# A change to a kernel

A Trainium2 kernel in Tile. Each change is traced through the code before it is run; then its result is given, and at the end why.

## The inputs

From the reference program:

~~~python
D_MODEL = 1024
BATCH = 1
SEQ = 512
DEPTH = 2
GRID_W = 64
CTX_LEN = 256
EPS = 1e-6
N_BRANCH = 4
BRANCH_W = D_MODEL // 2
CHUNK = GRID_W
CONV_W = 4
CONV_LEFT = 2
RG_W = BRANCH_W
RG_BLOCKS = 8
RG_BW = RG_W // RG_BLOCKS
RG_C = 8.0
GLA_H = 4
GLA_DK = BRANCH_W // (2 * GLA_H)
GLA_DV = BRANCH_W // GLA_H
GLA_RANK = 16
GLA_GATE_NORM = 16.0
HG_H = 4
HG_DK = 128
HG_DV = BRANCH_W // HG_H
ML_H = 4
ML_DK = BRANCH_W // ML_H
ML_DV = BRANCH_W // ML_H
N_GROUPS = 4
EXPERTS_PER_GROUP = 4
N_EXPERTS = N_GROUPS * EXPERTS_PER_GROUP
TOP_K = 2
D_EXPERT = D_MODEL // 2
MOE_BLOCK = 128
IN_WIDTH = sum(w for _, w in IN_PARTS)
kernel_name = 'hybrid_bidir_recurrent_hmoe_dit'
~~~

The reference program's inputs, by name, type and shape:

~~~text
x: float32 [1, 512, 1024]
c: float32 [1, 1024]
ctx: float32 [1, 256, 1024]
c_ctx: float32 [1024]
ada_w: float32 [2, 1024, 6144]
ada_b: float32 [2, 6144]
norm_mix_g: float32 [2, 1024]
norm_ffn_g: float32 [2, 1024]
w_in: float32 [2, 1024, 7216]
rg_conv_w: float32 [2, 4, 512]
rg_conv_b: float32 [2, 512]
rg_gate_w: float32 [2, 2, 2, 8, 64, 64]
rg_gate_b: float32 [2, 2, 2, 512]
rg_lambda: float32 [2, 2, 512]
gla_w_lr: float32 [2, 2, 16, 256]
gla_b_lr: float32 [2, 2, 256]
gla_norm_g: float32 [2, 128]
hgrn_lb_logits: float32 [2, 2, 512]
hgrn_norm_g: float32 [2, 128]
ml_conv_w: float32 [2, 4, 1024]
ml_conv_b: float32 [2, 1024]
ml_gate_b: float32 [2, 2, 2, 4]
ml_norm_g: float32 [2, 128]
w_branch: float32 [2, 4, 512, 1024]
w_merge: float32 [2, 1024, 4096]
b_merge: float32 [2, 4096]
w_out: float32 [2, 1024, 1024]
moe_w_group: float32 [2, 1024, 4]
moe_b_group: float32 [2, 4]
moe_w_expert: float32 [2, 1024, 16]
moe_b_expert: float32 [2, 16]
moe_w1: float32 [2, 16, 1024, 512]
moe_w3: float32 [2, 16, 1024, 512]
moe_w2: float32 [2, 16, 512, 1024]
final_norm_g: float32 [1024]
~~~

## The kernel

This version passes the check below. Parts that the changes do not touch are left out, as marked.

~~~python
from contextlib import ExitStack
import concourse.bass as bass
import concourse.tile as tile
from concourse import mybir
F32 = mybir.dt.float32
R32 = mybir.dt.float32r
BF16 = mybir.dt.bfloat16
I32 = mybir.dt.int32
AF = mybir.ActivationFunctionType
A = mybir.AluOpType
AX = mybir.AxisListType
PSUM = bass.MemoryType.PSUM
DRAM = bass.MemoryType.DRAM
ET = mybir.EngineType
D = 1024
KD = 8
NCTX = 256
NLAT = 512
TOK = NCTX + NLAT
NCH = TOK // 128
EPS = 1e-6
NE = 16
DE = 512
TW = 784
WT = 1024
OFF = {}
_o = 0
for _n, _w in (("rg_x", 512), ("rg_y", 512), ("gla_q", 256), ("gla_k", 256), ("gla_v", 512),
               ("gla_g", 512), ("gla_lr", 32), ("hg_q", 512), ("hg_i", 512), ("hg_f", 1024),
               ("hg_g", 512), ("ml_q", 512), ("ml_k", 512), ("ml_v", 512), ("ml_o", 512),
               ("ml_if", 16)):
    OFF[_n] = _o
    _o += _w
PACK = (("norm_mix_g", 8), ("rg_conv_w", 16), ("rg_conv_b", 4), ("rg_gate_b", 16), ("rg_lambda", 8),
        ("gla_b_lr", 4), ("gla_norm_g", 1), ("hgrn_norm_g", 1), ("ml_norm_g", 1), ("ml_conv_w", 32),
        ("ml_conv_b", 8), ("norm_ffn_g", 8))
PIN = (14, 0)
SLOTS = ((9, 10, 11, 0, 1, 2, 3, 4, 5, 6, 7, 8), (9, 10, 11, 6, 7, 8, 0, 1, 2, 3, 4, 5))
DPOS = 7
LA = (2, 1)
FILL = ((2, 4, 0, 0, 0, 0, 0), (2, 0, 0, 0, 0, 0, 0))
EU = ((0, 1, 1, 1), (1, 2, 2, 0))
ASPL = (0, 3)
class Carve:
    def __init__(self, k):
        self.k, self.cur, self.off = k, None, TW
    def tile(self, shape, dt=F32, name="", tag=None, bufs=1):
        n = 1
        for d in shape[1:]:
            n *= d
        w = n if dt != BF16 else (n + 1) // 2
        if self.off + w > TW:
            self.cur, self.off = self.k.t(), 0
        v = self.cur[: shape[0], self.off : self.off + w]
        self.off += w
        if dt != F32:
            v = v.bitcast(dt)[:, :n]
        if len(shape) == 3:
            v = v.rearrange("p (a b) -> p a b", b=shape[2])
        elif len(shape) == 4:
            v = v.rearrange("p (a b c) -> p a b c", b=shape[2], c=shape[3])
        return v
class Kern:
    def __init__(self, tc, ctx, ins, out):
        self.tc = tc
        self.nc = tc.nc
        self.ins = ins
        self.out = out
        self.ctx = ctx
        nc = self.nc
        self.V, self.S, self.G, self.T = nc.vector, nc.scalar, nc.gpsimd, nc.tensor
        self.cst = ctx.enter_context(tc.tile_pool(name="cst", bufs=1))
        self.wp = ctx.enter_context(tc.tile_pool(name="wp", bufs=1))
        self.dr = ctx.enter_context(tc.tile_pool(name="dr", bufs=1, space=DRAM))
        self.ps = ctx.enter_context(tc.tile_pool(name="ps", bufs=1, space=PSUM))
        self.n = 0
    def nm(self, s):
        self.n += 1
        return f"{s}{self.n}"
    def psum(self, tag):
        bufs = {"mm": 4, "sc": 2, "oo": 2}[tag]
        return self.ps.tile([128, 512], F32, name=self.nm(tag), tag=tag, bufs=bufs)
    def ct(self, shape, dt=F32, name="c"):
        return self.cst.tile(shape, dt, name=self.nm(name))
    def t(self, dt=F32):
        return self.mx.tile([128, TW], dt, name=self.nm("t"), tag="t", bufs=self.t_bufs)
    def tt(self):
        return self.t()[:, :TOK]
    def b24(self, dt=F32):
        return self.bp.tile([128, 8 * TOK], dt, name=self.nm("b"), tag="b24", bufs=3)
    def act(self, out, in_, func, scale=1.0, bias=0.0):
        if isinstance(bias, float) and bias not in (0.0, 1.0):
            bias = self.bias_col(bias)[: out.shape[0]]
        return self.S.activation(out, in_, func, bias=bias, scale=scale)
    def bias_col(self, v):
        if v not in self.bcols:
            c = self.ct([128, 1], name="bc")
            self.G.memset(c, v)
            self.bcols[v] = c
        return self.bcols[v]
    def consts(self):
        G, V = self.G, self.V
        self.bcols = {}
        self.ident = self.ct([128, 128], name="id")
        G.memset(self.ident, 1.0)
        G.affine_select(self.ident, self.ident, [[1, 128]], A.is_equal, 0.0, base=0, channel_multiplier=-1)
        ji = self.ct([128, 128], I32, name="ji")
        jj = self.ct([128, 128], I32, name="jj")
        G.iota(ji, [[1, 128]], base=0, channel_multiplier=0)
        G.iota(jj, [[0, 128]], base=0, channel_multiplier=1)
        V.tensor_tensor(ji, ji, jj, A.bitwise_xor)
        tmp = jj.bitcast(F32)
        self.lvl = {}
        for b in (8, 16, 32, 64):
            m = self.ct([128, 128], name="lv")
            V.tensor_scalar(m, ji, float(b), None, A.is_ge)
            V.tensor_scalar(tmp, ji, float(2 * b), None, A.is_lt)
            V.tensor_tensor(m, m, tmp, A.mult)
            self.lvl[b] = m.bitcast(I32)
        self.dgm = {}
        for b in (8, 16):
            for d in (0, 1):
                m = self.ct([128, 128], name="dg")
                V.tensor_scalar(m, ji, float(b), None, A.is_lt)
                s = 1 if d == 0 else -1
                G.affine_select(m, m, [[s, 128]], A.is_ge, 0.0, base=0, channel_multiplier=-s)
                self.dgm[b, d] = m
        self.big = []
        for d in (0, 1):
            m = self.ct([128, 128], name="bg")
            G.memset(m, 0.0)
            s = 1 if d == 0 else -1
            G.affine_select(m, m, [[s, 128]], A.is_ge, 1e30, base=0, channel_multiplier=-s)
            self.big.append(m)
        self.mk = self.ct([128, TOK + 1], name="mk")
        G.memset(self.mk, 1.0)
        G.memset(self.mk[:, 0 : TOK : 128], 0.0)
        G.memset(self.mk[:, TOK : TOK + 1], 0.0)
        self.seld = []
        for d in (0, 1):
            m = self.ct([8, 1], name="sd")
            G.memset(m, 1.0)
            s = -1 if d == 0 else 1
            G.affine_select(m, m, [[0, 1]], A.is_ge, 0.0, base=3 if d == 0 else -4, channel_multiplier=s)
            self.seld.append(m)
    def params(self, l):
        ins, G, V, T = self.ins, self.G, self.V, self.T
        rows = self.ct([128, 128], name="prow")
        P = {}
        r = 0
        for name, n in PACK:
            src = ins[name][l]
            if name in ("rg_gate_b",):
                src = src.rearrange("a b (t q) -> (a b t) q", q=128)
            elif len(src.shape) == 2:
                src = src.rearrange("a (t q) -> (a t) q", q=128)
            else:
                src = src.rearrange("(t q) -> t q", q=128)
            G.dma_start(rows[r : r + n, :], src)
            P[name] = (r, n)
            r += n
        if l == 1:
            for dd in (0, 1):
                G.dma_start(rows[r : r + 8, :], ins["hgrn_lb_logits"][dd].rearrange("a (t q) -> (a t) q", q=128))
                P["lb", dd] = (r, 8)
                r += 8
        cols = self.ct([128, 128 + 32], name="pcol")
        pt = self.psum("mm")
        T.transpose(pt[:, :r], rows[:r, :], self.ident[:r, :r])
        V.tensor_copy(cols[:, :r], pt[:, :r])
        rb = (self.mt() if l else self.wt())[:32, :128]
        G.dma_start(rb, ins["b_merge"][l].rearrange("(t q) -> t q", q=128))
        pt2 = self.psum("mm")
        T.transpose(pt2[:, :32], rb, self.ident[:32, :32])
        V.tensor_scalar(cols[:, 128:160], pt2[:, :32], 0.5, None, A.mult)
        P = {k: cols[:, a : a + n] for k, (a, n) in P.items()}
        P["hb_merge"] = cols[:, 128:160]
        return P
    def params2(self, l, P):
        ins, G, V = self.ins, self.G, self.V
        x = self.ct([128, 64], name="pext")
        P["hgate_b"] = x[:, 0:16]
        V.tensor_scalar(x[:, 0:16], P["rg_gate_b"], 0.5, None, A.mult)
        lam = P["rg_lambda"]
        w = self.ct([128, 5, 8], name="plam")
        V.tensor_scalar(w[:, 0], lam, -1.0, 0.0, A.mult, A.max)
        V.tensor_scalar(w[:, 1], lam, -1.0, None, A.mult)
        V.tensor_tensor(w[:, 1], w[:, 1], lam, A.min)
        self.act(w[:, 1], w[:, 1], AF.Exp)
        V.tensor_scalar(w[:, 2], w[:, 1], 2.0, None, A.add)
        V.reciprocal(w[:, 2], w[:, 2])
        V.tensor_tensor(w[:, 1], w[:, 1], w[:, 2], A.mult)
        V.tensor_tensor(w[:, 2], w[:, 1], w[:, 1], A.mult)
        V.memset(w[:, 3], 1.0 / 17.0)
        for c in (15, 13, 11, 9, 7, 5, 3, 1):
            V.tensor_tensor(w[:, 3], w[:, 3], w[:, 2], A.mult)
            V.tensor_scalar(w[:, 3], w[:, 3], 1.0 / c, None, A.add)
        V.tensor_tensor(w[:, 3], w[:, 3], w[:, 1], A.mult)
        V.scalar_tensor_tensor(w[:, 4], w[:, 3], 2.0, w[:, 0], A.mult, A.add)
        P["p4sp"] = x[:, 16:24]
        V.tensor_scalar(x[:, 16:24], w[:, 4], 4.0, None, A.mult)
        P["m4sp"] = x[:, 24:32]
        V.tensor_scalar(x[:, 24:32], w[:, 4], -4.0, None, A.mult)
        P["ngla_b"] = x[:, 32:36]
        V.tensor_scalar(x[:, 32:36], P["gla_b_lr"], -1.0, None, A.mult)
        for i, k in enumerate(("gla_norm_g", "hgrn_norm_g", "ml_norm_g")):
            P["h" + k] = x[:, 36 + i : 37 + i]
            V.tensor_scalar(P["h" + k], P[k], 0.5, None, A.mult)
        if l == 1:
            z = x[:, 40:48]
            V.tensor_tensor(z, P["lb", 1], P["lb", 0], A.subtract)
            self.act(z, z, AF.Exp)
            V.tensor_scalar(z, z, 1.0, None, A.add)
            V.reciprocal(z, z)
            P["hk"] = x[:, 48:56]
            V.tensor_scalar(x[:, 48:56], z, 0.5, None, A.mult)
            P["nhk"] = x[:, 56:64]
            V.tensor_scalar(x[:, 56:64], z, -0.5, None, A.mult)
        dq = self.nc.sync if l else G
        mg = self.ct([8, 4], name="mlg")
        gb = ins["ml_gate_b"][l]
        with self.nc.allow_non_contiguous_dma(reason="sixteen gate biases"):
            for d in (0, 1):
                dq.dma_start(mg[4 * d : 4 * d + 4, 0:1], gb[d, 0].unsqueeze(1))
                dq.dma_start(mg[4 * d : 4 * d + 4, 1:2], gb[d, 1].unsqueeze(1))
        G.tensor_scalar(mg[:, 2:3], mg[:, 1:2], -1.0, None, A.mult)
        P["mlg"] = mg
        mb = self.ct([128, 20], name="moeb")
        dq.dma_start(mb[:, 0:4], ins["moe_b_group"][l].unsqueeze(0).to_broadcast([128, 4]))
        dq.dma_start(mb[:, 4:20], ins["moe_b_expert"][l].unsqueeze(0).to_broadcast([128, 16]))
        P["moeb"] = mb
    def rsqrt(self, pool, x, n, scale):
        V = self.V
        w = pool.tile([128, 3, 24], F32, name=self.nm("rs"), tag="rs", bufs=3)
        a, y, z = w[:, 0, :n], w[:, 1, :n], w[:, 2, :n]
        V.tensor_scalar(a, x, scale, EPS, A.mult, A.add)
        V.tensor_scalar(y.bitcast(I32), a.bitcast(I32), 1, None, A.logical_shift_right)
        V.tensor_scalar(y.bitcast(I32), y.bitcast(I32), -1.0, float(0x5F3759DF), A.mult, A.add)
        for _ in range(3):
            V.scalar_tensor_tensor(z, y, -0.5, y, A.mult, A.mult)
            V.tensor_tensor(z, z, a, A.mult)
            V.scalar_tensor_tensor(y, z, 1.5, y, A.add, A.mult)
        return y
    def wt(self, dt=F32):
        return self.wp.tile([128, WT], dt, name=self.nm("w"), tag="w", bufs=9)
    def split(self, raw, eng=None, tile=None):
        n = raw.shape[1]
        tile = tile or (lambda: self.wt(R32))
        h = tile()[:, :n]
        lo = tile()[:, :n]
        self.S.copy(h, raw)
        (eng or self.V).tensor_tensor(lo, raw, h.bitcast(F32), A.subtract)
        return h, lo
    def wload(self, src, kt, nc_, eng=None):
        raw = self.wt()[:, : kt * nc_]
        (eng or self.nc.sync).dma_start(raw.rearrange("p (k n) -> p k n", n=nc_), src.rearrange("(k p) n -> p k n", p=128))
        h, lo = self.split(raw)
        return h.rearrange("p (k n) -> p k n", n=nc_), lo.rearrange("p (k n) -> p k n", n=nc_)
    def chunks(self, l):
        return ((0, 256), (256, 512)) if l == 0 else ((256, 512),)
    def proj(self, w, toks, kt=KD, x=None, M=128, c0=0):
        wh, wl = w
        xh, xl = x or self.u
        outs = [self.psum("mm")[:M, :n] for _, n in toks]
        for k in range(kt):
            for i, (a, b) in enumerate(((wh, xh), (wh, xl), (wl, xh))):
                for o, (t0, n) in zip(outs, toks):
                    self.T.matmul(o, a[:, k, c0 : c0 + M], b[:, k, t0 : t0 + n],
                                  start=(k == 0 and i == 0), stop=(k == kt - 1 and i == 2))
        return outs
    ALL = ((0, 256), (256, 512))
    def win(self, l, col, n=128):
        return self.ins["w_in"][l][:, col : col + n]
# ... lines 274 to 286 left out
    def evac(self, dst, outs, toks, func=AF.Copy, scale=1.0, bias=0.0, t0=0):
        for o, (a, n) in zip(outs, toks):
            self.act(dst[:, a - t0 : a - t0 + n], o, func, scale=scale, bias=bias)
    def ada_init(self, pool):
        T, V = self.T, self.V
        rows = pool.tile([24, 128], F32, name="crow")
# ... lines 293 to 297 left out
        s = pool.tile([128, 16], F32, name="cs")
        th = pool.tile([128, 16], F32, name="cth")
        ng = pool.tile([128, KD], F32, name="ng")
# ... lines 301 to 306 left out
        z = pool.tile([128, KD, 34], F32, name="ccz")
# ... lines 308 to 315 left out
        self.mod = [self.dr.tile([2, 6 * D], F32, name=f"mod{l}") for l in (0, 1)]
    def ada(self, n, P, split=None):
        for l, g in self.jobs[:n]:
            b = self.wp.tile([2, 512], F32, name=self.nm("ab"), tag="ab", bufs=3)
            self.G.dma_start(b, self.ins["ada_b"][l][g * 512 : g * 512 + 512].unsqueeze(0).to_broadcast([2, 512]))
            self.ada_mm(l, g, b, *((split, range(8), 1) if split else (self.wt, ())))
            self.ada_flush()
            self.pend = (l, P[l], g, b)
        del self.jobs[:n]
    def ada_flush(self):
        if self.pend:
            self.ada_tail(*self.pend)
        self.pend = None
    def ada_mm(self, l, g, b, tile, parts, kw=2):
        T, V = self.T, self.V
# ... lines 331 to 347 left out
    def ada_tail(self, l, P, g, b):
# ... lines 349 to 362 left out
        if part == 4:
            gr = self.wp.tile([2, 512], F32, name=self.nm("ab"), tag="ab", bufs=3)
# ... lines 365 to 368 left out
    def modrow(self, dst, l, part, which):
        self.nc.sync.dma_start(dst, self.mod[l][which, part * D : part * D + D].unsqueeze(0).to_broadcast([128, D]))
    def norm_mix(self, l, pool, hget):
        V, S, G, T = self.V, self.S, self.G, self.T
        AB = self.AB[l]
        uh = self.b24(R32).rearrange("p (k t) -> p k t", t=TOK)
        ul = self.b24(R32).rearrange("p (k t) -> p k t", t=TOK)
        st = pool.tile([128, NCH], F32, name=self.nm("ss"), tag="ss", bufs=1)
        for c in range(0, NCH, 2):
            w = 1 if c < 2 else 0
            hs = []
            for j in (c, c + 1):
                h = hget(j)
                junk = pool.tile([128, D], BF16, name=self.nm("jk"), tag="jk", bufs=1)
                S.activation(junk, h, AF.Square, accum_out=st[:, j : j + 1])
                hs.append(h)
            rs = self.rsqrt(pool, st[:, c : c + 2], 2, 1.0 / D)
            for j in (0, 1):
                if j:
                    S.activation(hs[j], hs[j], AF.Copy, scale=rs[:, j : j + 1])
                else:
                    V.tensor_scalar(hs[j], hs[j], rs[:, j : j + 1], None, A.mult)
            ts = slice(c * 128, c * 128 + 256)
            for a in range(0, KD, 2):
                pt = self.psum("mm")
                for i in (0, 1):
                    for j in (0, 1):
                        T.transpose(pt[:, i * 256 + j * 128 : i * 256 + j * 128 + 128], hs[j][:, (a + i) * 128 : (a + i + 1) * 128], self.ident)
                u = self.mt()
                for i in (0, 1):
                    k = a + i
                    s = slice(i * 256, i * 256 + 256)
                    if i:
                        V.tensor_scalar(u[:, s], pt[:, s], AB[:, w, 0, k : k + 1], AB[:, w, 1, k : k + 1], A.mult, A.add)
                    else:
                        self.act(u[:, s], pt[:, s], AF.Identity, scale=AB[:, w, 0, k : k + 1], bias=AB[:, w, 1, k : k + 1])
                uv = u.rearrange("p (k t) -> p k t", t=256)
                S.copy(uh[:, a : a + 2, ts], uv)
                (V if a % 4 else G).tensor_tensor(ul[:, a : a + 2, ts], uv, uh[:, a : a + 2, ts].bitcast(F32), A.subtract)
        self.u = (uh, ul)
    def first_norm(self, pool, X, c, xt=None):
        V, S, T = self.V, self.S, self.T
        if xt is None:
            xt = pool.tile([128, KD, TOK], F32, name="xt")
        st = pool.tile([128, 2], F32, name=self.nm("ss"), tag="ss", bufs=2)
        for j in (c, c + 1):
            self.nc.sync.dma_start(X[:, j], self.ins["ctx"][0][j * 128 : j * 128 + 128] if j < 2 else self.ins["x"][0][(j - 2) * 128 : (j - 1) * 128])
        for j in (0, 1):
            junk = pool.tile([128, D], BF16, name=self.nm("jk"), tag="jk", bufs=1)
# ... lines 418 to 433 left out
    def first_mod(self, xt, k0):
        V, S, G = self.V, self.S, self.G
        AB = self.AB[0]
        if k0 == 0:
            self.u = [self.b24(R32).rearrange("p (k t) -> p k t", t=TOK) for _ in (0, 1)]
        uh, ul = self.u
        for k in range(k0, k0 + 4):
            self.act(xt[:, k, :NCTX], xt[:, k, :NCTX], AF.Identity, scale=AB[:, 1, 0, k : k + 1], bias=AB[:, 1, 1, k : k + 1])
            V.tensor_scalar(xt[:, k, NCTX:], xt[:, k, NCTX:], AB[:, 0, 0, k : k + 1], AB[:, 0, 1, k : k + 1], A.mult, A.add)
            S.copy(uh[:, k], xt[:, k])
            (G if k % 2 else V).tensor_tensor(ul[:, k], xt[:, k], uh[:, k].bitcast(F32), A.subtract)
    def yout(self, y, src, i, keep=None):
        if i >= (4 if keep is None else keep):
            self.kept[i] = src
        else:
            self.G.dma_start(y[i], src)
    def newy(self, l, br):
        n = TOK - self.chunks(l)[0][0]
        return self.dr.tile([4, 128, n], F32, name=f"y{l}{br}")
# ... lines 453 to 468 left out
    def mt(self):
        return self.mtp.tile([128, 512], F32, name=self.nm("mt"), tag="mt", bufs=5)
    def rg(self, l, P):
        V, S, G, T = self.V, self.S, self.G, self.T
# ... lines 473 to 552 left out
    def groups(self, l):
        return ((0, 3), (3, 3)) if l == 0 else ((2, 4),)
    def gscan(self, l, q, kk, cc, sg, bd, heads, vs):
        V, S, G, T = self.V, self.S, self.G, self.T
# ... lines 557 to 560 left out
        for d in (0, 1):
# ... lines 562 to 567 left out
            dec = self.mx.tile([128, NCH], F32, name=self.nm("dc"), tag="dc", bufs=4)
# ... lines 569 to 590 left out
        def prod(kx, qx):
            res = []
            for hi, (p0, K, h) in enumerate(heads):
                for c0, n in grp:
                    ps = self.psum("sc")
                    for j in range(n):
                        s = slice((c0 + j) * 128, (c0 + j) * 128 + 128)
                        T.matmul(ps[:, j * 128 : j * 128 + 128], kx[p0 : p0 + K, s], qx[p0 : p0 + K, s], start=True, stop=True)
                    yield hi, c0, n, ch3(ps[:, : n * 128])
        for d in (0, 1):
            B = bd // 2
# ... lines 602 to 620 left out
        B = bd
# ... lines 622 to 665 left out
    def gate(self, l, gate_col, sig):
        V = self.V
# ... lines 668 to 679 left out
    def finish(self, l, o, hg, gt, y, i, keep=None):
        V, S, G, T = self.V, self.S, self.G, self.T
# ... lines 682 to 688 left out
        ss = self.mx.tile([128, NCH], F32, name=self.nm("fs"), tag="fs", bufs=2)
# ... lines 690 to 700 left out
    def cumsum(self, dst, src, d, rows=128):
        mk = self.mk[:rows]
        if d == 0:
            self.V.tensor_tensor_scan(dst, mk[:, 0:TOK], src, 0.0, A.mult, A.add)
        else:
            self.V.tensor_tensor_scan(dst[:, ::-1], mk[:, TOK:0:-1], src[:, ::-1], 0.0, A.mult, A.add)
    def small_in(self, l, P):
        V, S, G, T = self.V, self.S, self.G, self.T
# ... lines 709 to 714 left out
        tmp = self.mx.tile([128, KD, 16], F32, name=self.nm("tif"), tag="tif", bufs=1)
# ... lines 716 to 746 left out
        mp = self.mx.tile([8, 2, NCH], F32, name=self.nm("mp"), tag="mp", bufs=1)
# ... lines 748 to 765 left out
        dm = self.dr.tile([2, 8, TOK], F32, name=f"mlr{l}")
# ... lines 767 to 769 left out
    def small_cols(self, rt):
        V, T = self.V, self.T
        pt = self.psum("sc")
        for c in range(NCH):
            T.transpose(pt[:, c * 40 : c * 40 + 40], rt[:, c * 128 : c * 128 + 128], self.ident[:40, :40])
        col = self.mx.tile([128, NCH, 40], F32, name=self.nm("colt"), tag="colt", bufs=1)
        V.tensor_copy(col.rearrange("p c i -> p (c i)"), pt[:, : NCH * 40])
        return col
    def gla(self, l, P, lr):
        V, S, G, T = self.V, self.S, self.G, self.T
# ... lines 780 to 814 left out
    def hgrn(self, l, P):
        V, S, G, T = self.V, self.S, self.G, self.T
# ... lines 817 to 853 left out
    def mlstm(self, l, P, col, dm):
        V, S, G, T = self.V, self.S, self.G, self.T
# ... lines 856 to 858 left out
        W = 129
# ... lines 860 to 862 left out
        for h in range(4):
# ... lines 864 to 947 left out
            for c0, n in grp:
                for d in (0, 1):
# ... lines 950 to 958 left out
                    dn = self.mx.tile([128, 4], F32, name=self.nm("dn"), tag="dn", bufs=3)[:, :n]
# ... lines 960 to 972 left out
    def merge(self, l, P, br, y, acd, fin):
        V, S, G = self.V, self.S, self.G
# ... lines 975 to 996 left out
    def outproj(self, l, P, fin, hsrc, hm, rows, ep):
        V, S, G, T = self.V, self.S, self.G, self.T
# ... lines 999 to 1006 left out
        if l == 0:
            H = lambda c: b2[:, c * D : c * D + D]
        else:
            b3 = self.mx.tile([128, nt * D], F32, name="h2")
            H = lambda c: b3[:, c * D : c * D + D]
# ... lines 1012 to 1030 left out
        kc = self.rt.tile([128, 2, 20], F32, name=self.nm("kc"), tag="kc", bufs=1)
        for w in ws:
            V.tensor_tensor(kc[:, w], pk[:, 20 * w : 20 * w + 20], P["moeb"], A.add)
        st = self.rt.tile([128, NCH, 4], F32, name=self.nm("s2"), tag="s2", bufs=1)
# ... lines 1035 to 1071 left out
        rs = self.rt.tile([128, NCH], F32, name=self.nm("rsf"), tag="rsf", bufs=1)
# ... lines 1073 to 1075 left out
        lg = self.rt.tile([128, nt, 20], F32, name=self.nm("lg"), tag="lg", bufs=1)
# ... lines 1077 to 1096 left out
    def norm_ffn(self, l, H, rs, u2d, rows):
        V, G = self.V, self.G
        c0 = self.chunks(l)[0][0] // 128
        for j in range(NCH - c0):
            w = 1 if c0 + j < 2 else 0
            u2 = self.wt()
            for m, s in ((TOK, slice(0, TOK)), (256, slice(TOK, D))):
                V.scalar_tensor_tensor(u2[:, s], H(j)[:, s], rs[:, j : j + 1], rows[w, 4, m], A.mult, A.mult)
                (V if j % 3 == 0 else G).tensor_tensor(u2[:, s], u2[:, s], rows[w, 3, m], A.add)
            self.nc.sync.dma_start(u2d[j * 128 : j * 128 + 128, :], u2)
    def first_max(self, rp, x, nt, g=1):
        V = self.V
        tl = lambda sh, nm: rp.tile([128, nt] + ([g] if g > 1 else []) + sh, F32, name=self.nm(nm))
# ... lines 1110 to 1120 left out
    def route(self, l, lg):
        V, S, G, T = self.V, self.S, self.G, self.T
# ... lines 1123 to 1125 left out
        NS = 2 if l == 0 else 0
        NO = 12 if l == 0 else 8
        NB = NE + NS + NO
        n2 = 2 * nt
        io = dict(allow_small_or_imprecise_dtypes=True)
        self.w4 = rp.tile([128, 4], F32, name=self.nm("w4"))
        G.iota(self.w4, [[-1, 4]], base=4, channel_multiplier=0, **io)
        one = rp.tile([128, 128], BF16, name=self.nm("one"))
        G.memset(one, 1.0)
        ls = rp.tile([128, 128], BF16, name=self.nm("ls"))
        G.affine_select(ls, one, [[1, 128]], A.is_gt, 0.0, base=0, channel_multiplier=-1)
        eid = rp.tile([128, 16], F32, name=self.nm("eid"))
        G.iota(eid, [[1, 16]], base=0, channel_multiplier=0, **io)
        ir = rp.tile([128, 128], F32, name=self.nm("ir"))
        G.iota(ir, [[1, 128]], base=0, channel_multiplier=0, **io)
        val = rp.tile([128, 2, n2], F32, name=self.nm("val"))
        for c in (0, 1):
            G.iota(val[:, 0, c * nt : c * nt + nt], [[128, nt]], base=0, channel_multiplier=1, **io)
        onesr = rp.tile([128, 16], F32, name=self.nm("onr"))
# ... lines 1145 to 1148 left out
        e2 = rp.tile([128, nt, 4, 4], F32, name=self.nm("e2"))
        V.scalar_tensor_tensor(e2, oh1, -1e30, eg, A.mult, A.add)
        m2, oh2 = self.first_max(rp, e2, nt, 4)
        OH = rp.tile([128, 2, nt, 16], F32, name=self.nm("OH"))
# ... lines 1153 to 1155 left out
        O = rp.tile([128, nt, 16], BF16, name=self.nm("O"))
# ... lines 1157 to 1165 left out
        ci = rp.tile([128, 16], I32, name=self.nm("ci"))
        V.tensor_scalar(ci, pc, -1.0, None, A.add)
        ov = rp.tile([128, 16], I32, name=self.nm("ov"))
        V.tensor_scalar(ov, ci, 7, None, A.arith_shift_right)
        ri = rp.tile([128, nt * 16], I32, name=self.nm("ri"))
        V.tensor_copy(ri, pr)
        bi_ = rp.tile([128, nt * 16], I32, name=self.nm("bi"))
# ... lines 1173 to 1176 left out
        ovf = rp.tile([128, 16], F32, name=self.nm("ovf"))
        if NS:
            c2 = rp.tile([128, 16], F32, name=self.nm("c2"))
# ... lines 1180 to 1182 left out
            cmp = rp.tile([128, 16, 16], F32, name=self.nm("cmp"))
            V.tensor_tensor(cmp, c2.unsqueeze(2).to_broadcast([128, 16, 16]), c2.unsqueeze(1).to_broadcast([128, 16, 16]), A.is_gt)
            pos = rp.tile([128, 16], F32, name=self.nm("pos"))
            V.tensor_reduce(pos, cmp, AX.X, A.add)
            top = rp.tile([128, 16], F32, name=self.nm("top"))
# ... lines 1188 to 1193 left out
        inc = rp.tile([128, 16], F32, name=self.nm("inc"))
        V.tensor_tensor_scan(inc, onesr, ovf, 0.0, A.mult, A.add)
        nv = self.rt.tile([1, 1], I32, name=self.nm("nv"))
        V.tensor_copy(nv, inc[0:1, 15:16])
        exc = rp.tile([128, 16], F32, name=self.nm("exc"))
        V.tensor_tensor(exc, inc, ovf, A.subtract)
        bc = lambda x: x.unsqueeze(1).to_broadcast([128, nt, 16])
        df = rp.tile([128, 16], F32, name=self.nm("df"))
# ... lines 1202 to 1204 left out
        sb = rp.tile([128, nt, 16], F32, name=self.nm("sb"))
        V.tensor_tensor(sb, blk, bc(df), A.add)
        V.scalar_tensor_tensor(sb, blk, 0.0, sb, A.is_gt, A.mult)
        if NS:
            t4 = rp.tile([128, nt, 16], F32, name=self.nm("t4"))
            V.scalar_tensor_tensor(t4, blk, 1.0, bc(top), A.is_equal, A.mult)
            t5 = rp.tile([128, nt, 16], F32, name=self.nm("t5"))
# ... lines 1212 to 1215 left out
        bk = rp.tile([128, n2], F32, name=self.nm("bk"))
        rr = rp.tile([128, n2], F32, name=self.nm("rr"))
        t6 = rp.tile([128, n2, 16], F32, name=self.nm("t6"))
# ... lines 1219 to 1223 left out
        for c in (0, 1):
            o = rp.tile([128, nt, 128], F32, name=self.nm("o1"))
            V.tensor_tensor(o, ir.unsqueeze(1).to_broadcast([128, nt, 128]), rr[:, c * nt : c * nt + nt].unsqueeze(2).to_broadcast([128, nt, 128]), A.is_equal)
            o1 += [o[:, j] for j in range(nt)]
        o2 = [rp.tile([128, n2, NB], F32, name=self.nm("o2")) for _ in range(3)]
        V.tensor_tensor(o2[2], ir[:, :NB].unsqueeze(1).to_broadcast([128, n2, NB]), bk.unsqueeze(2).to_broadcast([128, n2, NB]), A.is_equal)
        V.tensor_tensor(o2[0], o2[2], val[:, 0].unsqueeze(2).to_broadcast([128, n2, NB]), A.mult)
        ti = self.rt.tile([128, NB], I32, name=self.nm("ti"))
        ws = self.rt.tile([128, NB], F32, name=self.nm("ws"))
        def table(i, dst):
            pk = self.psum("oo")[:, :NB]
            for q in range(n2):
                T.matmul(pk, o1[q], o2[i][:, q], start=q == 0, stop=q == n2 - 1)
            V.tensor_copy(dst, pk)
        table(0, ti)
        slot = self.rt.tile([128, 2, nt], I32, name=self.nm("slot"))
        V.scalar_tensor_tensor(slot.rearrange("p c j -> p (c j)"), bk, 128.0, rr, A.mult, A.add)
        pe = None
        if NS:
            pq = rp.tile([1, 16, 16], F32, name=self.nm("pq"))
            V.tensor_tensor(pq, pos[0:1].unsqueeze(1).to_broadcast([1, 16, 16]), eid[0:1].unsqueeze(2).to_broadcast([1, 16, 16]), A.is_equal)
            V.tensor_tensor(pq, pq, eid[0:1].unsqueeze(1).to_broadcast([1, 16, 16]), A.mult)
            pf = rp.tile([1, 16], F32, name=self.nm("pf"))
            V.tensor_reduce(pf, pq, AX.X, A.add)
            pe = self.rt.tile([1, 16], I32, name=self.nm("pe"))
            V.tensor_copy(pe, pf)
        ex = rp.tile([128, nt, 4], F32, name=self.nm("ex"))
        V.tensor_tensor(ex, lg[:, :, 0:4], gmax.unsqueeze(2).to_broadcast([128, nt, 4]), A.subtract)
        S.activation(ex, ex, AF.Exp)
        pg = rp.tile([128, nt], F32, name=self.nm("pg"))
# ... lines 1254 to 1257 left out
        dm = rp.tile([128, nt], F32, name=self.nm("dm"))
        V.tensor_reduce(dm, m2, AX.X, A.add)
        S.activation(dm, dm, AF.Exp)
        d1 = rp.tile([128, nt], F32, name=self.nm("d1"))
# ... lines 1262 to 1267 left out
        eo = rp.tile([1, NO], F32, name=self.nm("eo"))
        z1 = rp.tile([1, NO, 16], F32, name=self.nm("z1"))
        z2 = rp.tile([1, NO, 16], F32, name=self.nm("z2"))
# ... lines 1271 to 1277 left out
        ei = self.rt.tile([1, NO], I32, name=self.nm("ei"))
        V.tensor_copy(ei, eo)
        return dict(ws=ws, slot=slot, ti=ti, ei=ei, nv=nv, pe=pe, nt=nt, NO=NO, NS=NS, base=base)
    def unit(self, l):
        m, q = divmod(SLOTS[l][self.un % 12], 3)
        if self.ring[m] is None:
            self.ring[m] = self.b24()
        self.un += 1
        return self.ring[m][:, q * 2048 : q * 2048 + 2048]
# ... lines 1287 to 1300 left out
    def eload(self, l, e):
        return list(self.eparts(l, e))[-1]
    def resident(self, us, done={}):
        def get(i):
            if i in done:
                return done[i]
            m, q = divmod(i, 2)
            self.sp += 1
            return self.split(us[m][:, q * WT : q * WT + WT], eng=self.G if self.sp % 3 == 0 else self.V)
        return get
    def streamed(self, l, e):
        ws = [self.ins[k][l, bass.ds(e, 1)].rearrange("o a b -> (o a) b") for k in ("moe_w1", "moe_w3", "moe_w2")]
        def get(i):
            raw = self.wt()
            if i < 8:
                src = ws[i // 4].rearrange("(p k) n -> p k n", k=8)[:, 2 * (i % 4) : 2 * (i % 4) + 2]
            else:
                src = ws[2].rearrange("(p k) n -> p k n", k=4)[:, i - 8 : i - 7]
            self.nc.sync.dma_start(raw.rearrange("p (k n) -> p k n", n=src.shape[2]), src)
            return self.split(raw)
        return get
    def xprep(self, idx, u2d, early=False):
        V, S, T = self.V, self.S, self.T
        mp = self.mp
        x = self.wt() if early else mp.tile([128, D], F32, name=self.nm("x"), tag="x", bufs=2)
        self.G.indirect_dma_start(out=x, out_offset=None, in_=u2d, in_offset=bass.IndirectOffsetOnAxis(ap=idx, axis=0))
        xh = mp.tile([128, KD, 128], R32, name=self.nm("xh"), tag="xh", bufs=2)
        xl = mp.tile([128, KD, 128], R32, name=self.nm("xl"), tag="xl", bufs=2)
# ... lines 1329 to 1337 left out
    def mlp(self, xs, wcol, get, ydst):
        for _ in self.block(xs, wcol, get, ydst):
            pass
    def block(self, xs, wcol, get, ydst):
        V, S, T = self.V, self.S, self.T
# ... lines 1343 to 1366 left out
        hh = mp.tile([128, 4, 128], R32, name=self.nm("hh"), tag="hh", bufs=1)
        hl = mp.tile([128, 4, 128], R32, name=self.nm("hl"), tag="hl", bufs=1)
        f = lambda z: z.rearrange("p k t -> p (k t)")
        S.copy(f(hh), pt)
        V.tensor_tensor(f(hl), pt, f(hh).bitcast(F32), A.subtract)
        yield 8
        py = [self.psum("oo"), self.psum("oo")]
        for k in range(4):
            wh, wl = get(8 + k)
            for i, (a, b) in enumerate(((hh, wh), (hl, wh), (hh, wl))):
                for e in (0, 1):
                    T.matmul(py[e], a[:, k], b[:, 512 * e : 512 * e + 512], start=(k == 0 and i == 0), stop=(k == 3 and i == 2))
        yo = mp.tile([128, D], F32, name=self.nm("yo"), tag="yo", bufs=2)
        for e in (0, 1):
            s = slice(512 * e, 512 * e + 512)
            if self.g2 is None:
                S.activation(yo[:, s], py[e], AF.Copy, scale=wcol)
            else:
                V.scalar_tensor_tensor(yo[:, s], py[e], wcol, self.g2[:, s], A.mult, A.mult)
        self.nc.scalar.dma_start(ydst, yo)
    def moe(self, l, rt, pre, u2d, yd):
        tc, nc = self.tc, self.nc
        NS, NO, ei, ti, ws = rt["NS"], rt["NO"], rt["ei"], rt["ti"], rt["ws"]
        row = lambda b: yd[128 * b : 128 * b + 128, :]
        self.g2 = None
        if l == 1:
            self.g2 = self.mp.tile([128, D], F32, name="g2l")
            self.modrow(self.g2, l, 5, 0)
        xs = self.xprep(ti[:, 0:1], u2d, True)
        done = {0: self.split(pre[0][0][:, :WT], tile=lambda: self.mp.tile([128, WT], R32, name=self.nm("x"), tag="x", bufs=2))}
        nov = nc.values_load(rt["nv"], min_val=0, max_val=NO)
        with tc.If(nov > 0):
            with tc.For_i(0, nov, 1) as b:
                eb = nc.values_load(ei[:, bass.ds(b, 1)], engines=[ET.SP], min_val=0, max_val=NE - 1)
                ix = self.mp.tile([128, 1], I32, name=self.nm("ix"), tag="ix", bufs=1)
                wx = self.mp.tile([128, 1], F32, name=self.nm("wx"), tag="wx", bufs=1)
                self.V.tensor_copy(ix, ti[:, bass.ds(b + (NE + NS), 1)])
                self.V.tensor_copy(wx, ws[:, bass.ds(b + (NE + NS), 1)])
                self.mlp(self.xprep(ix, u2d, True), wx, self.streamed(l, eb), yd[bass.ds(128 * (b + (NE + NS)), 128), :])
        order = list(range(NE - NS))
        order[DPOS:DPOS] = range(NE - NS, NE)
        jobs = [(s, b) for s in order for b in ((s, s + NS) if s >= NE - NS and NS else (s,))]
        hs = {}
        def start(i):
            s, b = jobs[i]
            if s not in hs:
                if s < len(pre):
                    hs[s] = pre[s]
                elif NS and s > 1:
                    hs[s] = self.eload(l, nc.values_load(rt["pe"][:, s : s + 1], engines=[ET.SP], min_val=0, max_val=NE - 1))
                else:
                    hs[s] = self.eload(l, PIN[l] + s)
            x = self.xprep(ti[:, b : b + 1], u2d) if i else xs
            return self.block(x, ws[:, b : b + 1], self.resident(hs[s], {} if i else done), row(b))
        cur, n = start(0), 0
        for i in range(len(jobs)):
            while n < 7:
                next(cur)
                n += 1
                if n == 4 and i + 1 < len(jobs):
                    nxt = start(i + 1)
            next(cur)
            n = 0
            if i + 1 < len(jobs):
                for _ in range(LA[0]):
                    next(nxt)
                    n += 1
            next(cur)
            if i + 1 < len(jobs):
                for _ in range(LA[1]):
                    next(nxt)
                    n += 1
            next(cur, None)
            cur = nxt
    def combine(self, l, rt, yd, hm, pool):
        V, S, G = self.V, self.S, self.G
        c0 = rt["base"] // 128
        g2 = {}
        for w in (0, 1) if l == 0 else ():
            g2[w] = self.wt()
            self.modrow(g2[w], l, 5, w)
        H = self.hx[:, : rt["nt"] * D].rearrange("p (c d) -> p c d", d=D)
        for j in range(rt["nt"]):
            self.nc.sync.dma_start(H[:, j], hm[(c0 + j) * 128 : (c0 + j) * 128 + 128, :])
        def get(j):
            ys = []
            for k in (0, 1):
                yt = pool.tile([128, D], F32, name=self.nm("yt"), tag=(("x", "yo"), ("xh", "xl"))[j % 2][k], bufs=2)
                G.indirect_dma_start(out=yt, out_offset=None, in_=yd,
                                     in_offset=bass.IndirectOffsetOnAxis(ap=rt["slot"][:, k, j : j + 1], axis=0))
                ys.append(yt)
            h = H[:, j]
            if l == 0:
                V.tensor_tensor(ys[1], ys[1], ys[0], A.add)
                (G if j > 1 else V).tensor_tensor(ys[1], ys[1], g2[1 if c0 + j < 2 else 0], A.mult)
            else:
                (G if j == 3 else V).tensor_tensor(ys[1], ys[1], ys[0], A.add)
            V.tensor_tensor(h, h, ys[1], A.add)
            return h
        return get
    def run(self):
        tc, ins = self.tc, self.ins
        self.sp, self.kept, self.early = 0, {}, False
        self.pend = None
        self.jobs = [(0, g) for g in range(4, 12)] + [(1, g) for g in range(12)]
        self.rt = self.ctx.enter_context(tc.tile_pool(name="rt", bufs=1))
        self.bp = self.ctx.enter_context(tc.tile_pool(name="bp", bufs=1))
        self.consts()
        P = [None, None]
        u2d = [self.dr.tile([n, D], F32, name=f"u2d{l}") for l, n in enumerate((TOK, NLAT))]
        hm = [self.dr.tile([TOK, D], F32, name=f"hm{l}") for l in (0, 1)]
        h1 = self.dr.tile([TOK, D], F32, name="h1")
        yd = [self.dr.tile([128 * n, D], F32, name=f"yd{l}") for l, n in enumerate((NE + 14, NE + 8))]
        def hsrc(c, dst):
            src = ins["ctx"][0][c * 128 : c * 128 + 128] if c < 2 else ins["x"][0][(c - 2) * 128 : (c - 1) * 128]
            self.nc.scalar.dma_start(dst, src)
        def hsrc1(c, dst):
            self.nc.scalar.dma_start(dst, h1[c * 128 : c * 128 + 128, :])
        with tc.tile_pool(name="np", bufs=1) as pool:
            self.ada_init(pool)
            bias = {}
            for g in range(4):
                bias[g] = pool.tile([2, 512], F32, name=f"ab{g}")
                self.nc.gpsimd.dma_start(bias[g], ins["ada_b"][0][g * 512 : g * 512 + 512].unsqueeze(0).to_broadcast([2, 512]))
            X = self.b24().rearrange("p (c d) -> p c d", d=D)
            ar = lambda dt=F32: self.wt(dt) if dt == R32 else pool.tile([128, WT], F32, name=self.nm("ar"), tag="ar", bufs=6)
            xt = self.first_norm(pool, X, 0)
            self.ada_mm(0, 0, bias[0], ar, ASPL)
            self.first_norm(pool, X, 2, xt)
            self.ada_mm(0, 2, bias[2], ar, ASPL)
            self.first_norm(pool, X, 4, xt)
            self.ada_mm(0, 1, bias[1], ar, ASPL)
            self.ada_tail(0, self.ng, 0, bias[0])
            self.ada_tail(0, self.ng, 2, bias[2])
            self.first_mod(xt, 0)
            self.ada_mm(0, 3, bias[3], ar, ASPL)
            self.ada_tail(0, self.ng, 1, bias[1])
            self.ada_tail(0, self.ng, 3, bias[3])
            self.first_mod(xt, 4)
            P[0] = self.params(0)
            self.params2(0, P[0])
        for l in (0, 1):
            with tc.tile_pool(name=f"mt{l}", bufs=1) as self.mtp:
                with tc.tile_pool(name=f"mx{l}", bufs=1) as self.mx:
                    self.t_bufs = 21
                    n = TOK - self.chunks(l)[0][0]
                    acd = [self.dr.tile([8, 128, n], F32, name=f"ac{l}{i}") for i in range(3)]
                    fin = None
                    for i, y in enumerate(self.rg(l, P[l])):
                        if l == 0 and i == 0:
                            P[1] = self.params(1)
                            self.params2(1, P[1])
                        self.ada(FILL[l][0], P)
                        if i == 3:
                            lr, rtt, dm = self.small_in(l, P[l])
                    self.ada(FILL[l][1], P)
                    a, b = (NE + 2, NE + 14) if l == 0 else (NE, NE + 8)
                    col = []
                    for br, gen in ((1, self.gla(l, P[l], lr)), (2, self.hgrn(l, P[l])), (3, self.mlstm(l, P[l], col, dm))):
                        mg = self.merge(l, P[l], br - 1, y, acd, fin)
                        for y in gen:
                            if not col:
                                col.append(self.small_cols(rtt))
                            for _ in range(4 if br == 1 else 2):
                                next(mg)
                                self.ada(FILL[l][br + 1], P, self.t)
                                if br > 1 and a < b:
                                    zt = self.mt()
                                    self.G.memset(zt, 0.0)
                                    self.G.dma_start(yd[l][128 * a : 128 * a + 128, :].rearrange("p (q d) -> p q d", d=512),
                                                     zt.unsqueeze(1).to_broadcast([128, 2, 512]))
                                    a += 1
                        list(mg)
                with tc.tile_pool(name=f"hp{l}", bufs=1) as hp:
                    self.hx = hp.tile([128, 8 * TOK], F32, name=f"hx{l}")
                    with tc.tile_pool(name=f"mo{l}", bufs=1) as self.mx:
                        self.t_bufs = (14, 8)[l]
                        fin = self.hx.rearrange("p (k t) -> p k t", t=TOK)
                        for _ in self.merge(l, P[l], 3, y, acd, fin):
                            self.ada(FILL[l][5], P, self.t)
                        self.ada_flush()
                        rows = self.ffn_rows(l)
                        self.un = 0
                        ep = self.eparts(l, PIN[l])
                        H, rs, lg = self.outproj(l, P[l], fin, hsrc if l == 0 else hsrc1, hm[l], rows, ep)
                        self.ada(FILL[l][6], P)
                        for us in ep:
                            pass
                        pre = [us]
                        rt = self.route(l, lg)
                        self.norm_ffn(l, H, rs, u2d[l], rows)
                        self.ada_flush()
                    pre.append(self.eload(l, PIN[l] + 1))
                    with tc.tile_pool(name=f"mp{l}", bufs=1) as self.mp:
                        self.moe(l, rt, pre, u2d[l], yd[l])
                        get = self.combine(l, rt, yd[l], hm[l], self.mp)
                        if l == 0:
                            def hget(c):
                                h = get(c)
                                self.nc.sync.dma_start(h1[c * 128 : c * 128 + 128, :], h)
                                return h
                            self.norm_mix(1, self.mp, hget)
                        else:
                            fg = self.wt()
                            self.nc.sync.dma_start(fg, ins["final_norm_g"].unsqueeze(0).to_broadcast([128, D]))
                            ss = self.mp.tile([128, 4], F32, name="fss")
                            for j in range(0, 4, 2):
                                hs = [get(j), get(j + 1)]
                                for i in (0, 1):
                                    jk = self.mp.tile([128, D], BF16, name=self.nm("jk"), tag="jk", bufs=1)
                                    self.S.activation(jk, hs[i], AF.Square, accum_out=ss[:, j + i : j + i + 1])
                                rs = self.rsqrt(self.mp, ss[:, j : j + 2], 2, 1.0 / D)
                                for i in (0, 1):
                                    self.V.scalar_tensor_tensor(hs[i], hs[i], rs[:, i : i + 1], fg, A.mult, A.mult)
                                    t = (j + i) * 128
                                    self.nc.sync.dma_start(self.out[0][t : t + 128, :], hs[i])
def kernel(**inputs):
    import numpy as np
    import concourse.bacc as bacc
    from concourse.bass_utils import run_bass_kernel_spmd
    arrs = {k: np.ascontiguousarray(v) for k, v in inputs.items()}
    nc = bacc.Bacc("TRN2", target_bir_lowering=False, num_devices=1)
    ins = {k: nc.dram_tensor(f"in_{k}", v.shape, mybir.dt.from_np(v.dtype), kind="ExternalInput").ap() for k, v in arrs.items()}
    out = nc.dram_tensor("out_y", (1, NLAT, D), F32, kind="ExternalOutput").ap()
    with tile.TileContext(nc) as tc, ExitStack() as ctx:
        Kern(tc, ctx, ins, out).run()
    r = run_bass_kernel_spmd(nc, [{f"in_{k}": v for k, v in arrs.items()}], core_ids=[0])
    return r.results[0]["out_y"]
~~~

## The check

Each version is built for the chip and then run in the instruction-level simulator with its race detector on. The run must end, and the outputs must be finite and agree with the reference within bounds. A version can fail by a data race, a semaphore race, a deadlock, NaN or inf, wrong values, a read of memory that it has not written, or a refusal by the build. The simulator fills memory that was never written with NaN and refuses most reads of bytes that still belong to an earlier tile. Tile gives a tile its slot at its first write; tiles of one tag take their slots in the order in which the code first writes them, while other ready work may be reordered; a deadlock over slots is found when the kernel is built.

## Change 1, to the kernel above

~~~diff
--- before.py
+++ after.py
@@ -38,7 +38,7 @@
 SLOTS = ((9, 10, 11, 0, 1, 2, 3, 4, 5, 6, 7, 8), (9, 10, 11, 6, 7, 8, 0, 1, 2, 3, 4, 5))
 DPOS = 7
 LA = (2, 1)
-FILL = ((2, 4, 0, 0, 0, 0, 0), (2, 0, 0, 0, 0, 0, 0))
+FILL = ((2, 1, 0, 0, 0, 0, 3, 0), (2, 0, 0, 0, 0, 0, 0, 0))
 EU = ((0, 1, 1, 1), (1, 2, 2, 0))
 ASPL = (0, 3)
 class Carve:
@@ -1566,6 +1566,7 @@
                                 self.nc.sync.dma_start(h1[c * 128 : c * 128 + 128, :], h)
                                 return h
                             self.norm_mix(1, self.mp, hget)
+                            self.ada(FILL[l][7], P)
                         else:
                             fg = self.wt()
                             self.nc.sync.dma_start(fg, ins["final_norm_g"].unsqueeze(0).to_broadcast([128, D]))
~~~

### Trace

1. Hunks, in order.
 - Hunk 1 replaces `FILL`. Row 0 goes from (2, 4, 0, 0, 0, 0, 0) to (2, 1, 0, 0, 0, 0, 3, 0). Row 1 gains a trailing 0. This moves work among `self.ada(...)` calls, touching tags "w" (9 slots) and "ab" (3 slots), PSUM and probably `self.AB[1]`.
 - Hunk 2 adds `self.ada(FILL[l][7], P)` after `self.norm_mix(1, self.mp, hget)`, in the `l == 0` branch.

2. Hunk 2 first. With l = 0 the count is `FILL[0][7]` = 0. The loop `for l, g in self.jobs[:n]` runs over an empty list and `del self.jobs[:n]` removes nothing. No instruction is emitted. Index 7 exists in both rows, and the branch never runs for l = 1.

3. Job counts. `self.jobs` holds (0, 4..11) and (1, 0..11): 20 jobs. The `rg` body is partly left out, but `if i == 3` sets `lr`, so at least four yields occur. With four, the old order is 4·2 = 8 jobs, then 4 at index 1, then 8 in layer 1: 20 exactly. The new order is 8, then 1, then 3 at index 6, then 8: also 20. Whatever the yield count in layer 0, 1 + 3 equals the old 4, so layer 0 ends with the same number consumed.

4. Does layer 0 still get all its modulation rows in time? After four trips, jobs (0, 4)..(0, 11) have had `ada_mm`, and `self.pend` holds (0, 11). The one job at index 1, (1, 0), runs `ada_mm` and then `self.ada_flush()`, which issues the tail for (0, 11). `pend` becomes (1, 0). That tail still precedes `ffn_rows(0)` and the later `modrow(g2[w], l, 5, w)`.

5. Is (1, 0) overwritten while pending? No: `self.ada_flush()` after the merge loop issues its tail and sets `pend` to None. The passing order flushed (1, 3) at this very point, so `ada_tail` already runs with the "mo0" pool current and `P[1]` set.

6. The index 6 call by hand. The first job, (1, 1), writes `b`, runs `ada_mm`, finds `pend` None, and pends. The second, (1, 2), runs `ada_mm`, tails (1, 1), and pends. The third, (1, 3), tails (1, 2) and pends. Who issues the tail of (1, 3)? After `self.norm_ffn(l, H, rs, u2d[l], rows)` there is another `self.ada_flush()`, which had nothing to do before. All four groups of parts 0 and 1 therefore have their tails issued before `moe`, and `norm_mix(1, ...)` reads `AB = self.AB[l]` later in code order. Tile orders that read behind those writes.

7. "ab" slots: three. At most one pending `b` and one new `b` are live here. `if part == 4` allocates an extra `gr`, but groups 1..3 at 512 columns of 1024 give parts 0, 1, 1, so none is made here. Two live tiles in three slots is enough.

8. Can the moved `ada_mm` calls deadlock on "w"? They pass `self.wt` and `()` because `split` is None, as index 1 does. The nine slots turn over in first-write order. A cycle would need an earlier "w" tile with a reader later in code than the call. `outproj` returns `H`, `rs` and `lg`: `H` in layer 0 is `b2[:, c * D : c * D + D]`, while `rs` and `lg` have tiles in `self.rt`. The pieces `rows[w, 4, m]` are keyed by `TOK` and 256, which fits "t" tiles of 784 columns rather than 1024-column "w" tiles, though `ffn_rows` is left out. The `u2 = self.wt()` tiles come after the call. No held "w" tile is visible.

9. The suspended generator `ep`: `eparts` is partly left out, but `unit` draws from `self.b24()`, and `resident` reads `us[m][:, q * WT : ...]` from those units. `ada` takes no "b24" slot in the printed lines, so its order with `H` and the ring is unchanged.

10. PSUM: `outproj` has already returned, so no printed accumulator of it has a reader after the call; `route` takes its "oo" tiles later. The body of `ada_mm` is unseen, so its tag is not known, but no printed tile is held across the call.

11. Layer 1 then starts with (1, 4), as before: 8 jobs in `rg`, and the last tail at the flush after merge. `mod[1]` parts 2 to 5 keep their old timing. The arithmetic of each job is unchanged, so values should not move.

12. Weighing: no fault is found. The riskiest new access is `norm_mix(1)` reading `AB[1]` after the late (1, 3) job; the `self.ada_flush()` following `norm_ffn` closes it. What remains is slot pressure from left-out bodies. The forecast is a pass.

Verdict before the run: it passes the check (chance of passing: 88 in 100).

### Result

The version passed the check.

## Why change 1 passed

A near version produced NaN or inf:

~~~text
NonfiniteError: mod1_164 has 98304 nan elements, 100%
~~~

From that version to this one:

~~~diff
--- before.py
+++ after.py
@@ -39,5 +39,5 @@
 DPOS = 7
 LA = (2, 1)
-FILL = ((2, 1, 0, 0, 0, 0, 3), (1, 0, 0, 0, 0, 0, 0))
+FILL = ((2, 1, 0, 0, 0, 0, 3, 0), (2, 0, 0, 0, 0, 0, 0, 0))
 EU = ((0, 1, 1, 1), (1, 2, 2, 0))
 ASPL = (0, 3)
@@ -1567,4 +1567,5 @@
                                 return h
                             self.norm_mix(1, self.mp, hget)
+                            self.ada(FILL[l][7], P)
                         else:
                             fg = self.wt()
~~~

The change redistributes a fixed list of 20 jobs: `[(0, g) for g in range(4, 12)] + [(1, g) for g in range(12)]`. It is most easily broken if the `FILL` entries no longer consume the list before `ffn_rows` reads the rows. With four trips of the `rg` loop, which `if i == 3` and the near version's message both fit, this version takes 2·4 + 1 + 3 = 12 jobs in layer 0 and 2·4 = 8 in layer 1: all 20.

The leading 2 of `FILL`'s second row keeps that right. The near version has 1 there, so layer 1 takes four jobs, (1, 4) to (1, 7), and the total is 16. Groups 8 to 11, parts 4 and 5 of `mod[1]`, are never computed. The message reports 98304 NaN elements, 100%, in `mod1_164`. That equals 128 · 768, a broadcast of `TOK` columns, which matches the first piece of a row used as `rows[w, 4, m]`. The read is likely in `ffn_rows`, whose body is left out. The deciding rule is the code's job count, with the check's NaN fill.

The late jobs are safe too: `self.ada_flush()` after `norm_ffn` issues the tail of (1, 3) before `norm_mix(1, self.mp, hget)`. The added `self.ada(FILL[l][7], P)` has count 0.

On a chip. No chip run of this version is shown, and a pass in the simulator leaves that open.

The trace in hindsight. The forecast was right. Steps 3, 6 and 11 decided it: 8 + 1 + 3 + 8 = 20 jobs, every tail flushed before its reader.

Step 12 ranked the late `AB[1]` write as the riskiest access; the near version shows that the layer 1 count in steps 3 and 11 was the more fragile place. The trip count of four rested on the partly left-out `rg`; the 98304 elements support it, since five trips would leave only (1, 11) undone in the near version.

Steps 8 to 10 rested on the left-out `ada_mm`, `outproj`, `eparts` and `ffn_rows`. The pass settles that the moved calls cause no slot deadlock in the build and no wrong read in the simulator.

To carry over. When jobs from one list are moved between call sites by a table of counts, add up the counts times their loop trips against the list's length. Then check that the last pending tail is flushed before the first reader of its rows.
